# A change to a kernel

A Trainium2 kernel in raw Bass. Each change is traced through the code before it is run; then its result is given, and at the end why.

## The inputs

From the reference program:

~~~python
D_MODEL = 1024
BATCH = 1
SEQ = 1024
DEPTH = 1
CHUNK = 64
D_MIX = D_MODEL
D_CONV = D_MIX // 2
CONV_GROUPS = 8
CONV_WIDTH = 31
HEAD_DIM = 64
N_HEADS = (D_MIX - D_CONV) // HEAD_DIM
N_KV = 2
GROUP = N_HEADS // N_KV
WINDOW = 128
WINDOW_CHUNKS = WINDOW // CHUNK
IN_COLS = 2 * D_CONV + N_HEADS * HEAD_DIM + 2 * N_KV * HEAD_DIM
N_EXPERTS = 32
TOP_K = 4
D_FF = D_MODEL
SWIGLU_LIMIT = 7.0
SWIGLU_ALPHA = 1.702
EXPERT_BLOCK = 128
EPS = 1e-5
kernel_name = "hybrid_conformer_swa_sink_moe_block"
_drawn_inputs = setup_inputs
def setup_inputs(seed: int = 0) -> dict:
    key = jax.random.key(seed)
    ks = jax.random.split(key, 20)
    f32 = jnp.float32
    nrm = lambda k, shape, s: jax.random.normal(k, shape, f32) * s
    return {
        "x": nrm(ks[0], (BATCH, SEQ, D_MODEL), 1.0),
        "norm1_g": 1.0 + nrm(ks[1], (D_MODEL,), 0.02),
        "w_in": nrm(ks[2], (D_MODEL, IN_COLS), D_MODEL ** -0.5),
        "conv_w": nrm(ks[3], (CONV_WIDTH, D_CONV), CONV_WIDTH ** -0.5),
        "conv_b": nrm(ks[4], (D_CONV,), 0.02),
        "conv_ln_g": 1.0 + nrm(ks[5], (D_CONV,), 0.02),
        "conv_ln_b": nrm(ks[6], (D_CONV,), 0.02),
        "q_norm_g": 1.0 + nrm(ks[7], (HEAD_DIM,), 0.02),
        "k_norm_g": 1.0 + nrm(ks[8], (HEAD_DIM,), 0.02),
        "sinks": nrm(ks[9], (N_HEADS,), 1.0),
        "w_out": nrm(ks[10], (D_MIX, D_MODEL), D_MIX ** -0.5),
        "norm2_g": 1.0 + nrm(ks[11], (D_MODEL,), 0.02),
        "router_w": nrm(ks[12], (D_MODEL, N_EXPERTS), D_MODEL ** -0.5),
        "router_b": nrm(ks[13], (N_EXPERTS,), 0.01),
        "w1": nrm(ks[14], (N_EXPERTS, D_MODEL, 2 * D_FF), D_MODEL ** -0.5),
        "b1": nrm(ks[15], (N_EXPERTS, 2 * D_FF), 0.02),
        "w2": nrm(ks[16], (N_EXPERTS, D_FF, D_MODEL), D_FF ** -0.5),
        "b2": nrm(ks[17], (N_EXPERTS, D_MODEL), 0.02),
    }
def setup_inputs(seed=0):
    import zlib
    import numpy as np
    out = dict(_drawn_inputs(seed))
    spreads = {}
    factors = {'q_norm_g': 6.055, 'k_norm_g': 3.577, 'sinks': 4.121, 'b1': 5.498, 'b2': 6.289}
    for name, (base, spread) in spreads.items():
        noise = np.random.default_rng([zlib.crc32(name.encode()), seed]).standard_normal(out[name].shape)
        drawn = base * np.exp(spread * noise) if base else spread * noise
        out[name] = __import__('jax').numpy.asarray(drawn.astype(out[name].dtype))
    for name, factor in factors.items():
        out[name] = (out[name] * factor).astype(out[name].dtype)
    return out
~~~

## The kernel

This version passes the check below. Parts that the changes do not touch are left out, as marked.

~~~python
from contextlib import ExitStack
import numpy as np
import concourse.bass as bass
from concourse import mybir
P = 128
SEQ, D = 1024, 1024
NT = SEQ // P
KD = D // P
D_CONV, WIDTH = 512, 31
CT = D_CONV // P
PAD = WIDTH - 1
HD, NH, NKV = 64, 8, 2
GROUP = NH // NKV
QKV = NH * HD + 2 * NKV * HD
CHUNK = 64
WIN = 3 * CHUNK
NE, TOPK, FF = 32, 4, 1024
MT = FF // P
SLOTS = 256
WIDTHS = [128, 136, 144, 152, 176, 192, 256]
TQ = 64
QMAX = NE + SEQ * TOPK // SLOTS
QROW = D // 4 + NE
# ... lines 24 to 26 left out
HALF = 512
BANK_PAIRS = ((0, 2), (1, 3))
def hybrid_block(nc, x, norm1_g, w_in, conv_w, conv_b, conv_ln_g, conv_ln_b, q_norm_g, k_norm_g, sinks,
                 w_out, norm2_g, router_w, router_b, w1, b1, w2, b2, out):
    f32, bf16, i32, u32 = mybir.dt.float32, mybir.dt.bfloat16, mybir.dt.int32, mybir.dt.uint32
    ALU, ACT, AX = mybir.AluOpType, mybir.ActivationFunctionType, mybir.AxisListType
    ds = bass.ds
    x2 = x.rearrange("b s d -> (b s) d")
# ... lines 35 to 40 stand in the diff
            return ctx.enter_context(nc.sbuf_tensor(name, shape, dt))
        def sem(name):
            return ctx.enter_context(nc.semaphore(name))
        KW = 256
        arena = sb("arena", [P, 184 * KW + 192])
        def part(kib, *shape):
            at = int(kib * KW)
            n = int(np.prod(shape))
            flat = arena[:, at:at + n]
            if len(shape) == 1:
                return flat
            if len(shape) == 2:
                return flat.rearrange("p (a b) -> p a b", a=shape[0])
            return flat.rearrange("p (a b c) -> p a b c", a=shape[0], b=shape[1])
        w1_sb = part(0, KD, 2 * FF)
        w2_sb = part(64, MT, D)
        xT = part(96, KD, SLOTS)
        act = part(104, MT, SLOTS)
        yT = part(112, KD, SLOTS)
        g1 = part(120, 2, SLOTS)
        sg = part(122, 2, SLOTS)
        l1 = part(124, 2, SLOTS)
        tt = part(126, 2, SLOTS)
        gath = part(128, 2, ROW)
# ... lines 65 to 71 stand in the diff
        sq = part(2.5, QKV - NKV * HD)
        qn = part(5, GROUP + 1, NKV, HD)
        qT = part(7.5, GROUP, P)
        S = part(9.5, NH, WIN)
        prob = part(15.5, NH, SLOTS)
        PTc = part(23.5, NH, P)
        PTp = part(27.5, NH, CHUNK)
        w_qkv = part(32, KD, QKV)
        sigb = part(56, 2, HALF)
        valb = part(60, 2, HALF)
        w_cv = part(64, KD, 2 * D_CONV)
        w_o = part(64, KD, D)
        uT = part(96, KD, SEQ)
        hb = part(96, 4, D)
        vrow = part(112, 2, ROW)
        zT = part(128, CT, PAD + SEQ)
        sqT = part(56, CT, HALF)
        xh = part(128, 2, D)
        vT = part(136, KD, P)
        sqx = part(24, D)
# ... lines 92 to 100 left out
        b2_rows = part(160, D)
        ident = sb("ident", [P, P])
# ... lines 103 to 151 left out
        tabI = sb("tabI", [P, 3 * TQ + 4], i32)
# ... lines 153 to 155 left out
        idx_next = sb("idx_next", [P, 2], i32)
        first_rows = sb("first_rows", [2, 2], i32)
        idx_pass = sb("idx_pass", [P, 2], i32)
        idx_cur = sb("idx_cur", [P, 2], i32)
        gate_cur = sb("gate_cur", [P, 2])
        gsel = sb("gsel", [P, 2, 4])
        gate_pass = sb("gate_pass", [P, 2])
# ... lines 163 to 168 stand in the diff
        lnv = sb("lnv", [P, 2, NT // 2])
        lnr = sb("lnr", [P, 2, NT // 2])
        b1c = sb("b1c", [P, 2 * MT])
        G1, G2, CB, LG, LB, QG, KG, CW = 0, 8, 16, 20, 24, 28, 29, 32
        def col(c):
            return cols[:, c:c + 1]
        bank = [ctx.enter_context(nc.psum_tensor(f"bank{b}", [P, HALF], f32)) for b in range(8)]
        x_in = [sem(f"x_in{t}") for t in range(NT)]
        wcv_in, wqkv_in, wo_in = [sem(f"wcv_in{i}") for i in range(2)], sem("wqkv_in"), sem("wo_in")
        first_tap, gate_mm, val_mm, rden_ready, s_clear = (
            sem(n) for n in ("first_tap", "gate_mm", "val_mm", "rden_ready", "s_clear"))
        rows_in, small_in = sem("rows_in"), sem("small_in")
        xh_in = [sem(f"xh_in{i}") for i in range(2)]
        b2_in, ident_ready, consts = sem("b2_in"), sem("ident_ready"), sem("consts")
        cols_mm, cols_done, b1_mm, b1_done = sem("cols_mm"), sem("cols_done"), sem("b1_mm"), sem("b1_done")
        xsq, xss, xrs, u_ready = sem("xsq"), sem("xss"), sem("xrs"), sem("u_ready")
        ut_mm, ut_act, ut_dve = sem("ut_mm"), sem("ut_act"), sem("ut_dve")
        glu_mm, glu_ev, z_ready = sem("glu_mm"), sem("glu_ev"), sem("z_ready")
        q_mm, kv_mm, q_ev, kv_ev = sem("q_mm"), sem("kv_mm"), sem("q_ev"), sem("kv_ev")
        hss, hrs, qn_ready = sem("hss"), sem("hrs"), sem("qn_ready")
        qt_mm, qt_ev, s_mm, s_ev = sem("qt_mm"), sem("qt_ev"), sem("s_mm"), sem("s_ev")
        m_ready, e_ready, p_ready = sem("m_ready"), sem("e_ready"), sem("p_ready")
        pt_mm, pt_ev, o_mm, o_ev = sem("pt_mm"), sem("pt_ev"), sem("o_mm"), sem("o_ev")
        conv_done, mean_mm, cen_done, csq_done, var_mm = (sem(n) for n in (
            "conv_done", "mean_mm", "cen_done", "csq_done", "var_mm"))
        lvar, lrs, ln_mm, cn_done, mix_ready = (sem(n) for n in ("lvar", "lrs", "ln_mm", "cn_done", "mix_ready"))
        wo_mm, h_half, h_ready, h_sq, h_rs, v_ready = (sem(n) for n in (
            "wo_mm", "h_half", "h_ready", "h_sq", "h_rs", "v_ready"))
        vt_mm, vt_ev, lg_mm, lg_neg, eg_ready, gate_ready, mask_ready, lt_mm, lt_ev, fold_ready = (
            sem(n) for n in ("vt_mm", "vt_ev", "lg_mm", "lg_neg", "eg_ready", "gate_ready", "mask_ready", "lt_mm", "lt_ev",
                             "fold_ready"))
        y_ready = sem("y_ready")
        row_out = [sem(f"row_out{i}") for i in range(2)]
        h_out = [sem(f"h_out{i}") for i in range(4)]
        rank_mm, diag_ready, tab_mm, tab_ready = (sem(n) for n in ("rank_mm", "diag_ready", "tab_mm", "tab_ready"))
        w1_in = [sem(f"w1_in{c}") for c in range(2)]
        w2_in = [sem(f"w2_in{c}") for c in range(2)]
        oh_ready, idx_mm, idx_ready = sem("oh_ready"), sem("idx_mm"), sem("idx_ready")
        gath_in = [sem(f"gath_in{h}") for h in range(2)]
        first_tok_ready = sem("first_tok_ready")
        quad_in, g2_in, spots_ready, spread_mm, idx_q_ready = (sem(n) for n in (
            "quad_in", "g2_in", "spots_ready", "spread_mm", "idx_q_ready"))
        xt_mm, xt_ev, cur_ready = sem("xt_mm"), sem("xt_ev"), sem("cur_ready")
# ... lines 212 to 218 stand in the diff
        ATTN = range(NT)
        EARLY, UNITS = 2, 2 * CT
        def unit_of(s):
            return EARLY + s if EARLY + s < UNITS else None
        block = ctx.enter_context(nc.Block())
        def store_rows(sp, t):
            sp.wait_ge(h_ready, t + 1)
            sp.dma_start(out2[t * P:(t + 1) * P, :], hb[:, t % 4, :]).then_inc(h_out[t % 4], 16)
            sp.wait_ge(gate_ready, t + 1)
            sp.dma_start(rows_d[t * P:(t + 1) * P, :], vrow[:, t % 2, :]).then_inc(row_out[t % 2], 16)
        def expert(w, e):
            return w[e] if isinstance(e, int) else w[ds(e, 1), :, :].rearrange("e a b -> (e a) b")
        def load_w1(sp, c, e):
            src = expert(w1, e)
            for side in range(2):
                lo = side * FF + c * HALF
                sp.dma_start(w1_sb[:, :, lo:lo + HALF],
                             src[:, lo:lo + HALF].rearrange("(k p) n -> p k n", p=P)).then_inc(w1_in[c], 16)
        def load_w2(sp, c, e):
            src = expert(w2, e)
            sp.dma_start(w2_sb[:, :, c * HALF:(c + 1) * HALF],
                         src[:, c * HALF:(c + 1) * HALF].rearrange("(k p) n -> p k n", p=P)).then_inc(w2_in[c], 16)
# ... lines 241 to 246 stand in the diff
                return v.rearrange("(r c) -> r c", r=n)
            as_rows = [(rows30[0:8, :], rows(norm1_g, 8)), (rows30[8:16, :], rows(norm2_g, 8)),
                       (rows30[16:20, :], rows(conv_b, 4)), (rows30[20:24, :], rows(conv_ln_g, 4)),
                       (rows30[24:28, :], rows(conv_ln_b, 4)),
                       (rows30[28:29, 0:HD], rows(q_norm_g, 1)), (rows30[28:29, HD:P], rows(q_norm_g, 1)),
                       (rows30[29:30, 0:HD], rows(k_norm_g, 1)), (rows30[29:30, HD:P], rows(k_norm_g, 1)),
                       (rows_cw[0:WIDTH, :], conv_w)]
            assert len(as_rows) == N_ROWS
            for dst, src in as_rows:
                sp.dma_start(dst, src).then_inc(rows_in, 16)
            for t in range(NT):
                sp.dma_start(xin[:, t, :], x2[t * P:(t + 1) * P, :]).then_inc(x_in[t], 16)
            for i, (lo, n) in enumerate(((0, P), (P, D_CONV - P))):
                for side in range(2):
                    at = side * D_CONV + lo
# ... lines 262 to 266 left out
            for g in range(NKV):
                lo = D_CONV + g * GROUP * HD
                sp.dma_start(w_o[g * HD:(g + 1) * HD, CT:KD, :],
                             w_out[lo:lo + GROUP * HD, :].rearrange("(j p) n -> p j n", p=HD)).then_inc(wo_in, 16)
            sp.wait_ge(conv_done, 2)
            sp.dma_start(g2_row, norm2_g.rearrange("(o n) -> o n", o=1).to_broadcast([P, D])).then_inc(g2_in, 16)
# ... lines 273 to 294 left out
            sp.wait_ge(tab_ready, 1)
            n_pass = sp.value_load(tabI[0:1, 3 * TQ:3 * TQ + 1], min_val=NE, max_val=QMAX)
            with sp.Fori(1, n_pass) as q:
                e = sp.value_load(tabI[0:1, ds(q, 1)], min_val=0, max_val=NE - 1)
# ... lines 299 to 306 stand in the diff
        def mixed_bank(t):
            return 6 if t == 0 else 2 * (t % 2)
        def older_bank(s):
            return 5 if s == NT - 1 else 2
        def o_bank(s):
            return 4 if s == NT - 1 else 3
        def gather_first(pool):
            pool.wait_ge(idx_ready, 1)
            pool.sem_inc(pool_past, 1)
            for h in range(2):
                pool.indirect_dma_start(out=gath[:, h, :], out_offset=None, in_=rows_d,
                                        in_offset=bass.IndirectOffsetOnAxis(ap=idx_next[:, h:h + 1], axis=0)
                                        ).then_inc(gath_in[h], 16)
        def gather_quads(pool, groups):
            pool.sem_inc(pool_past, 1)
            for g in groups:
# ... lines 323 to 332 stand in the diff
            def link(ins):
                own[0] += 1
                ins.then_inc(pool_own, 1)
                pool.wait_ge(pool_own, own[0])
            def rsqrt_mean(dst, src, n, done):
                w = src.shape[-1]
                link(pool.tensor_scalar(src, src, 1.0 / n, EPS, ALU.mult, ALU.add))
                pool.tensor_tensor(dst, src, mhalf[:, 0:w], ALU.pow).then_inc(done, 1)
            link(pool.memset(ident[:], 0.0))
            link(pool.affine_select(out=ident[:], in_=ident[:], compare_op=ALU.not_equal, fill=1.0, base=0,
                                    pattern=[[-1, P]], channel_multiplier=1))
            pool.sem_inc(ident_ready, 1)
            link(pool.memset(mhalf[:, 0:16], -0.5))
            link(pool.memset(zT[:, :, 0:PAD], 0.0))
            for t in range(NT):
                pool.wait_ge(xss, t + 1)
                rsqrt_mean(rs[:, 0, t:t + 1], ss[:, 0, t:t + 1], D, xrs)
# ... lines 350 to 365 left out
            pool.sem_inc(consts, 1)
            def glu(i):
                pool.wait_ge(glu_ev, 2 * (i + 1))
                c, h = divmod(i, 2)
                pool.tensor_tensor(zT[:, c, PAD + h * HALF:PAD + (h + 1) * HALF], sigb[:, i % 2, :],
                                   valb[:, i % 2, :], ALU.mult).then_inc(z_ready, 1)
# ... lines 372 to 389 left out
            for t in range(NT):
                pool.wait_ge(h_sq, t + 1)
                rsqrt_mean(rs[:, 2, t:t + 1], ss[:, 2, t:t + 1], D, h_rs)
            for i in range(2):
                pool.wait_ge(row_out[i], 16 * (NT // 2))
            gather_first(pool)
            for i in range(4):
                pool.wait_ge(h_out[i], 16 * (NT // 4))
# ... lines 398 to 423 stand in the diff
            def sigmoids():
                for m in range(MT):
                    a.wait_ge(g1_ready, q8 + m + 1)
# ... lines 427 to 466 stand in the diff
            def link(ins):
                own[0] += 1
                ins.then_inc(act_own, 1)
                a.wait_ge(act_own, own[0])
            def rows(v, n):
                return v.rearrange("(r c) -> r c", r=n)
            small = [(rows_b1, b1.rearrange("e (m c) -> (e m) c", c=P).rearrange("(g r) c -> r g c", r=P)),
                     (rw[:], router_w.rearrange("(k p) e -> p k e", p=P)),
                     (sink[:], rows(sinks, 1).to_broadcast([P, NH])),
                     (rb[:], rows(router_b, 1).to_broadcast([P, NE]))]
# ... lines 477 to 482 left out
            def take_uT(g):
                h, k = divmod(g, KD)
                a.wait_ge(ut_mm, g + 1)
                a.activation(uT[:, k, h * HALF:(h + 1) * HALF], bank[6][:], ACT.Copy, scale=col(G1 + k)
# ... lines 487 to 489 left out
            for dst, src in small:
                a.dma_start(dst, src).then_inc(small_in, 16)
# ... lines 492 to 498 left out
            def take_gate(i, src):
                if i >= 2:
                    a.wait_ge(z_ready, i - 1)
                a.activation(sigb[:, i % 2, :], src[:], ACT.Sigmoid).then_inc(glu_ev, 1)
            def take_val(i, src):
                a.activation(valb[:, i % 2, :], src[:], ACT.Copy).then_inc(glu_ev, 1)
            def tap_zero(i):
                c, h = divmod(i, 2)
                a.wait_ge(z_ready, i + 1)
                a.activation(cT[:, c, h * HALF:(h + 1) * HALF], zT[:, c, h * HALF:(h + 1) * HALF], ACT.Identity,
                             scale=col(CW + c * WIDTH), bias=col(CB + c)).then_inc(first_tap, 1)
# ... lines 510 to 514 left out
            def take_q(s):
                a.wait_ge(q_mm, s + 1)
                a.activation(qs[:, 0:HALF], bank[4][:], ACT.Copy)
                a.activation(sq[:, 0:HALF], bank[4][:], ACT.Square).then_inc(q_ev, 1)
            def take_kv(s):
# ... lines 520 to 524 left out
                a.activation(vv[:, s, :], bank[5][:, P:2 * P], ACT.Copy).then_inc(kv_ev, 1)
# ... lines 526 to 530 left out
            def take_scores(s):
# ... lines 532 to 535 left out
                lo = CHUNK if s == 0 else 0
                for n, b in enumerate(BANK_PAIRS[0] + BANK_PAIRS[1]):
                    a.wait_ge(s_mm, 4 * s + n + 1)
                    src = bank[b][:, 0:2 * WIN].rearrange("p (h w) -> p h w", h=2)
                    a.activation(S[0:CHUNK, 2 * b:2 * b + 2, lo:2 * CHUNK], src[0:CHUNK, :, lo:2 * CHUNK], ACT.Copy,
                                 scale=HD ** -0.5)
                    a.activation(S[CHUNK:P, 2 * b:2 * b + 2, CHUNK:], src[CHUNK:P, :, CHUNK:], ACT.Copy,
                                 scale=HD ** -0.5).then_inc(s_ev, 1)
# ... lines 544 to 558 left out
            def take_PT(s):
                for g in range(NKV):
                    a.wait_ge(pt_mm, 3 * s + g + 1)
                    a.activation(PTc[:, g * GROUP:(g + 1) * GROUP, :],
                                 bank[g][:].rearrange("p (j q) -> p j q", j=GROUP), ACT.Copy).then_inc(pt_ev, 1)
# ... lines 564 to 570 left out
            def squares(h):
                if h == 1:
                    a.wait_ge(var_mm, 1)
                for c in range(CT):
                    a.wait_ge(cen_done, CT * h + c + 1)
                    a.activation(sqT[:, c, :], cT[:, c, h * HALF:(h + 1) * HALF], ACT.Square).then_inc(csq_done, 1)
            def swish(h):
                for c in range(CT):
                    a.wait_ge(cn_done, CT * h + c + 1)
                    src = cT[:, c, h * HALF:(h + 1) * HALF]
                    a.activation(src, src, ACT.Silu, bias=col(LB + c), scale=col(LG + c)).then_inc(mix_ready, 1)
# ... lines 582 to 622 left out
            def take_vT(t, sides=(0, 1)):
                if t >= 1:
                    a.wait_ge(lt_mm, t)
                for b in sides:
                    a.wait_ge(vt_mm, 2 * t + b + 1)
                    a.activation(vT[:, 4 * b:4 * b + 4, :], bank[4 + b][:].rearrange("p (k q) -> p k q", k=4),
                                 ACT.Copy).then_inc(vt_ev, 1)
            def take_lT(t):
                a.wait_ge(lt_mm, t + 1)
                a.activation(lgT[:], bank[6][:, 0:P], ACT.Copy).then_inc(lt_ev, 1)
            def gate_exp(t):
                a.wait_ge(lg_neg, t + 1)
                a.activation(eg[:], lg[:], ACT.Exp, bias=gs[:, 0:1]).then_inc(eg_ready, 1)
# ... lines 636 to 655 left out
            for h in range(2):
                a.wait_ge(gath_in[h], 16)
                a.activation(first_tok[:, h, :].rearrange("p (k q r) -> p q k r", k=KD, q=4),
                             gath[:, h, :].rearrange("p (q c) -> p q c", q=4)[:, :, 0:D // 4]
                             .rearrange("p q (k r) -> p q k r", k=KD), ACT.Copy
                             ).then_inc(first_tok_ready, 1)
            for i in range(2):
                a.wait_ge(h_out[i], 16 * (NT // 4))
            for i in range(4):
                a.wait_ge(xt_mm, i + 1)
                for k in (2 * i, 2 * i + 1):
# ... lines 667 to 672 stand in the diff
                over = a.value_load(tabI[0:1, ds(q + 64, 1)])
                act_pass(a, q, over)
        OWN = 32
        def take_codes(v):
            return v.tensor_copy(idf[:], bank[6][:, 0:4])
        def take_idx(v, dst):
            codes = idf[:].rearrange("p (h c) -> p c h", c=2)
            return v.scalar_tensor_tensor(dst, codes[:, 0], float(P), codes[:, 1], ALU.mult, ALU.add)
        def dve_pass(v, q, e, e_next, prep, one_hots):
            q8 = v.snap(q * 8)
            q32 = v.snap(q * OWN)
            own = [0]
            def link(ins):
                own[0] += 1
                ins.then_inc(dve_loop, 1)
                v.wait_ge(dve_loop, q32 + own[0])
            link(v.tensor_copy(b1c[:], b1T[:, ds(e * (2 * MT), 2 * MT)]))
            def hidden_a(m):
                r = m % 2
                if m >= 2:
                    v.wait_ge(act_ready, q8 + (m - 1))
                v.wait_ge(hid_mm, q8 + m + 1)
                v.tensor_scalar(g1[:, r, :], bank[r][:, 0:SLOTS], b1c[:, m:m + 1], LIMIT, ALU.add, ALU.min
                                ).then_inc(g1_ready, 1)
                v.tensor_scalar(l1[:, r, :], bank[r][:, SLOTS:], b1c[:, MT + m:MT + m + 1], LIMIT + 1.0,
                                ALU.add, ALU.min).then_inc(hid_free, 1)
            def hidden_b(m):
                r = m % 2
                v.wait_ge(sg_ready, q8 + m + 1)
                own[0] += 1
                v.tensor_tensor(tt[:, r, :], g1[:, r, :], sg[:, r, :], ALU.mult).then_inc(dve_loop, 1)
                v.wait_ge(dve_loop, q32 + own[0])
                v.sem_inc(sg_free, 1)
                v.scalar_tensor_tensor(act[:, m, :], l1[:, r, :], 1.0 - LIMIT, tt[:, r, :], ALU.max, ALU.mult
                                       ).then_inc(act_ready, 1)
            link(prep(rank[:, :, ds(e_next, 1)].rearrange("p t o -> p (t o)"), baseB[:, ds(q + 1, 1)]))
            one_hots()
            hidden_a(0)
            for m in range(1, MT):
                hidden_a(m)
                if m < MT - 1:
                    hidden_b(m - 1)
                if m == MT - 2:
                    hidden_b(m)
                if m == 2:
                    v.wait_ge(idx_mm, q + 2)
                    link(take_codes(v))
                    link(take_idx(v, idxf[:]))
                    link(v.tensor_copy(idx_pass[:], idx_next[:]))
                    v.tensor_copy(idx_next[:], idxf[:]).then_inc(idx_ready, 1)
# ... lines 723 to 738 stand in the diff
                if g % 2 == 1:
# ... lines 740 to 754 stand in the diff
            own = [0]
            def link(ins):
                own[0] += 1
                ins.then_inc(dve_own, 1)
                v.wait_ge(dve_own, own[0])
# ... lines 760 to 762 left out
            def norm_x(t):
                v.wait_ge(xrs, t + 1)
                v.tensor_scalar(xin[:, t, :], xin[:, t, :], rs[:, 0, t:t + 1], None, ALU.mult).then_inc(u_ready, 1)
            def take_uT(g):
                h, k = divmod(g, KD)
                v.wait_ge(ut_mm, g + 1)
                v.tensor_scalar(uT[:, k, h * HALF:(h + 1) * HALF], bank[7][:], col(G1 + k), None, ALU.mult
# ... lines 770 to 796 left out
            v.tensor_scalar_add(b1v[:, :, MT:], b1v[:, :, MT:], 1.0).then_inc(b1_done, 1)
# ... lines 798 to 804 left out
            def tap(c, lo, hi, j):
                v.wait_ge(first_tap, 2 * c + hi)
                lo, n = lo * HALF, (hi - lo) * HALF
# ... lines 808 to 810 left out
                if c == CT - 1 and j == WIDTH - 1:
                    v.sem_inc(conv_done, 1)
# ... lines 813 to 817 left out
            def norm_qk(s, blocks):
# ... lines 819 to 829 left out
                v.tensor_tensor(qn[:, GROUP], qs[:, HALF:HALF + P].rearrange("p (g d) -> p g d", g=NKV),
                                r[:, NH:10].unsqueeze(2).to_broadcast([P, NKV, HD]), ALU.mult).then_inc(qn_ready, 1)
# ... lines 832 to 849 left out
            def rescale(h):
                v.wait_ge(ln_mm, h + 1)
                v.wait_ge(cen_done, CT * (h + 1))
                for c in range(CT):
                    t_ = cT[:, c, h * HALF:(h + 1) * HALF]
                    v.tensor_tensor(t_, t_, bank[4][:], ALU.mult).then_inc(cn_done, 1)
# ... lines 856 to 883 left out
            def residual(t, sides=(0, 1)):
# ... lines 885 to 887 left out
                for b in sides:
                    v.wait_ge(wo_mm, 2 * t + b + 1)
                    v.tensor_tensor(hb[:, t % 4, b * HALF:(b + 1) * HALF], bank[mixed_bank(t) + b][:],
                                    xh[:, t % 2, b * HALF:(b + 1) * HALF], ALU.add).then_inc(h_ready if b else h_half, 1)
            def norm_v(t):
# ... lines 893 to 897 left out
                src = hb[:, t % 4, :].rearrange("p (k q r) -> p q k r", k=KD, q=4)
# ... lines 899 to 903 left out
            def route(t):
# ... lines 905 to 921 left out
                v.tensor_scalar(vrow[:, t % 2, :].rearrange("p (q c) -> p q c", q=4)[:, :, D // 4:],
                                gg[:].unsqueeze(1).to_broadcast([P, 4, NE]), gs[:, 2:3], None, ALU.mult).then_inc(gate_ready, 1)
# ... lines 924 to 957 left out
            take_idx(v, idx_next[:]).then_inc(idx_ready, 1)
# ... lines 959 to 977 left out
            link(v.tensor_reduce(t1(OWN_KEY), hits, AX.X, ALU.add))
            v.tensor_scalar(t1(OWN_CIRC), t1(OWN_KEY), qcol[:], 1.0 / P, ALU.subtract, ALU.mult)
            link(v.tensor_scalar(hits, keys, t1(OWN_KEY), None, ALU.is_lt))
            link(v.tensor_reduce(t1(AT), hits, AX.X, ALU.add))
            link(v.tensor_scalar(hits, circ, t1(OWN_CIRC), None, ALU.is_equal))
            v.tensor_reduce(t1(RUN), hits, AX.X, ALU.add)
            link(v.tensor_tensor(t1(WRAP), t1(OWN_CIRC), tier[:, 0:1], ALU.add))
            link(v.scalar_tensor_tensor(t1(PACK), t1(WRAP), float(P), t1(RUN), ALU.mult, ALU.add))
            link(v.tensor_scalar(t1(TIER), t1(WRAP), float(len(WIDTHS)), -float(len(WIDTHS)), ALU.is_ge, ALU.mult))
            link(v.tensor_tensor(t1(TIER), t1(TIER), t1(WRAP), ALU.add))
            link(v.tensor_scalar(place[:], iota_c[:, 0:TQ], t1(AT), None, ALU.is_equal))
            for i, c in enumerate((EXPERT, TIER, PACK, BASE)):
                last = v.tensor_scalar(diag[:, i * TQ:(i + 1) * TQ], place[:], t1(c), None, ALU.mult)
            last.then_inc(diag_ready, 1)
            v.wait_ge(tab_mm, 1)
            v.tensor_copy(tabI[:, 0:3 * TQ], bank[1][:, 0:3 * TQ])
            v.tensor_copy(baseB[:], bank[1][:, 3 * TQ:4 * TQ])
            v.tensor_scalar(tabI[:, 3 * TQ + 1:3 * TQ + 2], wraps[:], 0.0, 1.0, ALU.is_gt, ALU.add)
            v.tensor_scalar(tabI[:, 3 * TQ:3 * TQ + 1], dead[:], -1.0, float(P), ALU.mult, ALU.add).then_inc(tab_ready, 1)
# ... lines 997 to 1002 stand in the diff
            link(v.tensor_tensor(rka[:], rka[:], nE[:].unsqueeze(1).to_broadcast([P, NT, NE]), ALU.add))
# ... lines 1004 to 1009 stand in the diff
            n_pass = v.value_load(tabI[0:1, 3 * TQ:3 * TQ + 1], min_val=NE, max_val=QMAX)
            with v.Fori(0, n_pass) as q:
                e = v.value_load(tabI[0:1, ds(q, 1)])
                e_next = v.value_load(tabI[0:1, ds(q + 1, 1)])
                dve_pass(v, q, e, e_next, prep, one_hots)
        def pe_pass(pe, q, n, slots_to_tokens):
            mm = pe.matmul
            q2, q4, q8 = pe.snap(q * 2), pe.snap(q * 4 + 4), pe.snap(q * 8)
            q16, q32 = pe.snap(q * 16 + 16), pe.snap(q * 32 + 32)
            for m in range(MT):
                if m % 4 == 0:
                    pe.wait_ge(w1_in[m // 4], q32)
                pe.wait_ge(hid_free, q8 + m + 1)
                for side in range(2):
                    lo = side * FF + m * P
                    for k in range(KD):
                        if m == 0 and side == 0 and k == 0:
                            pe.wait_ge(xt_ev, q4)
                        last = mm(bank[m % 2][:, side * SLOTS:side * SLOTS + n],
                                  w1_sb[:, k, lo:lo + P], xT[:, k, 0:n],
                                  start=k == 0, stop=k == KD - 1)
                last.then_inc(hid_mm, 1)
# ... lines 1032 to 1064 stand in the diff
                    pe.wait_ge(yt_ev, q2)
                for m in ms:
                    if b == 0:
                        pe.wait_ge(act_ready, q8 + m + 1)
                    last = mm(bank[4 + b][:], act[:, m, 0:P], w2_sb[:, m, b * HALF:(b + 1) * HALF],
                              start=m == 0, stop=m == MT - 1)
                if MT - 1 in ms:
                    last.then_inc(yt_mm, 1)
            if n == P:
                down_rows(0, range(MT))
                down_rows(1, range(MT))
                return
            down(0, range(MT - 1))
# ... lines 1078 to 1090 stand in the diff
            pe.wait_ge(ident_ready, 1)
            pe.wait_ge(rows_in, 16 * N_ROWS)
            pe.transpose(bank[4][:, 0:30], rows30[0:30, :], ident[0:30, 0:30])
            for c in range(CT):
                last = pe.transpose(bank[4][:, CW + c * WIDTH:CW + (c + 1) * WIDTH], rows_cw[0:WIDTH, c * P:(c + 1) * P],
                                    ident[0:WIDTH, 0:WIDTH])
            last.then_inc(cols_mm, 1)
            def trans_u(h):
                pe.wait_ge(u_ready, 4 * (h + 1))
                for g in range(h * KD, (h + 1) * KD):
                    if g >= 2:
                        pe.wait_ge(ut_act if g % 2 == 0 else ut_dve, g // 2)
                    for t in range(4):
                        last = pe.transpose(bank[6 + g % 2][:, t * P:(t + 1) * P],
                                            xin[:, 4 * h + t, (g % KD) * P:(g % KD + 1) * P], ident[:])
                    last.then_inc(ut_mm, 1)
            def gated(i, side, dst):
                c, h = divmod(i, 2)
                lo = side * D_CONV + c * P
# ... lines 1110 to 1113 left out
            for i in range(EARLY):
# ... lines 1115 to 1122 left out
                pe.wait_ge(ut_act, KD // 2 * (i + 1))
                pe.wait_ge(ut_dve, KD // 2 * (i + 1))
# ... lines 1125 to 1155 left out
            def trans_q(s):
# ... lines 1157 to 1164 left out
                pe.transpose(bank[7][:, 0:P], flat[:, GROUP, :], ident[:]).then_inc(qt_mm, 1)
# ... lines 1166 to 1207 left out
            def out_half(t, part_, sides=(0, 1), ins=range(CT)):
# ... lines 1209 to 1221 left out
                for b in sides:
                    for i in ins:
                        src = (aT if part_ == 0 else cT)[:, i, t * P:(t + 1) * P]
# ... lines 1225 to 1293 left out
            def fold_logits(u):
                pe.wait_ge(lt_ev, u + 1)
                mm(bank[6][:, P:P + NE], lgT[:], fold[:], start=True, stop=True).then_inc(lg_mm, 1)
# ... lines 1297 to 1378 left out
            def first_x(i, h):
                if i >= 2 and h == 0:
                    pe.wait_ge(xt_ev, i - 1)
                for k in (2 * i, 2 * i + 1):
                    at = (k % 2) * SLOTS + h * P
                    last = pe.transpose(bank[6 + i % 2][:, at:at + P], first_tok[:, h, k * P:(k + 1) * P], ident[:])
                if h == 1:
                    last.then_inc(xt_mm, 1)
            for h in range(2):
# ... lines 1388 to 1390 left out
                if h == 0:
                    keep_busy(3)
                    pe.wait_ge(diag_ready, 1)
                    mm(bank[1][:, 0:4 * TQ], ones_f[:], diag[:], start=True, stop=True).then_inc(tab_mm, 1)
# ... lines 1395 to 1400 stand in the diff
            done = pe.alloc_register("passes_done")
            pe.reg_mov(done, 0)
            with pe.Fori(0, n_laps) as lap:
                lap_base = pe.snap(lap * (len(WIDTHS) * P))
                def passes(length, n):
                    with pe.Fori(0, length):
                        q = pe.snap(done, min_val=0, max_val=QMAX - 1)
                        pe_pass(pe, q, n, slots_to_tokens)
                        pe.reg_add(done, done, 1)
                for i, n in enumerate(WIDTHS):
                    first = pe.snap(done, min_val=0, max_val=QMAX)
                    entry = pe.value_load(tabI[0:1, ds(first + 2 * TQ, 1)])
                    entry = pe.snap(entry - lap_base)
# ... lines 1414 to 1419 stand in the diff
    import concourse.bacc as bacc
    from concourse.bass_utils import run_bass_kernel_spmd
    nc = bacc.Bacc("TRN2", target_bir_lowering=False, num_devices=1)
    arrays, args = {}, []
    for name in _INS:
        a = np.ascontiguousarray(inputs[name])
        arrays[f"in_{name}"] = a
        args.append(nc.dram_tensor(f"in_{name}", a.shape, mybir.dt.from_np(a.dtype), kind="ExternalInput").ap())
    out = nc.dram_tensor("out", (1, SEQ, D), mybir.dt.float32, kind="ExternalOutput").ap()
# ... lines 1429 to 1431 left out
~~~

## The check

Each version is built for the chip and then run in the instruction-level simulator with its race detector on. The run must end, and the outputs must be finite and agree with the reference within bounds. A version can fail by a data race, a semaphore race, a deadlock, NaN or inf, wrong values, a read of memory that it has not written, or a refusal by the build. The simulator fills memory that was never written with NaN and refuses most reads of bytes that still belong to an earlier tile.

## Change 1, to the kernel above

~~~diff
--- before.py
+++ after.py
@@ -35,6 +35,7 @@
     out2 = out.rearrange("b s d -> (b s) d")
     rows_d = nc.dram_tensor("token_rows", [SEQ, ROW], f32, kind="Internal").ap()
     quads_d = rows_d.rearrange("s (q c) -> (s q) c", q=4)
+    out_quads = out2.rearrange("s (q c) -> (s q) c", q=4)
     with ExitStack() as ctx:
         ctx.enter_context(nc.allow_non_contiguous_dma(reason="small constants"))
         def sb(name, shape, dt=f32):
@@ -65,7 +66,9 @@
         gath_q = part(128, 8, QROW)
         first_tok = part(120, 2, D)
         g2_row = part(140, D)
-        ytok = part(144.5, 2, D)
+        y_quads = part(144.5, 8, D // 4)
+        y_turned = part(164.5, 8, D // 4)
+        ytok = part(172.5, D)
         zeros = part(140, D)[0:2, :]
         onehot = part(152.5, 1024).bitcast(bf16).rearrange("p (t s) -> p t s", t=NT)
         qs = part(0, QKV - NKV * HD)
@@ -163,6 +166,11 @@
         idxf = sb("idxf", [P, 2])
         spots = sb("spots", [P, 2, 4])
         idx_q = sb("idx_q", [P, 8], i32)
+        idx_q_pass = sb("idx_q_pass", [P, 8], i32)
+        idx_q_cur = sb("idx_q_cur", [P, 8], i32)
+        gate_q_pass = sb("gate_q_pass", [P, 8])
+        gate_q_cur = sb("gate_q_cur", [P, 8])
+        b2c = sb("b2c", [P, KD])
         copies = sb("copies", [P, P])
         quad = sb("quad", [P, 4])
         quad_id = sb("quad_id", [P, 1])
@@ -212,7 +220,8 @@
         hid_mm, hid_free, g1_ready, sg_ready, sg_free, act_ready = (sem(n) for n in (
             "hid_mm", "hid_free", "g1_ready", "sg_ready", "sg_free", "act_ready"))
         y_mm, yT_ev, yt_mm, yt_ev = sem("y_mm"), sem("yT_ev"), sem("yt_mm"), sem("yt_ev")
-        added = [sem(f"added{i}") for i in range(2)]
+        added, landed, turned, quads_ready, b2c_in = (sem(n) for n in (
+            "added", "landed", "turned", "quads_ready", "b2c_in"))
         pool_past = sem("pool_past")
         dve_own, act_own, pool_own, dve_loop = sem("dve_own"), sem("act_own"), sem("pool_own"), sem("dve_loop")
         N_ROWS, N_SMALL = 10, 4
@@ -241,6 +250,7 @@
         def load_b2(sp, e):
             src = b2[e:e + 1, :] if isinstance(e, int) else b2[ds(e, 1), :]
             sp.dma_start(b2_rows, src.to_broadcast([P, D])).then_inc(b2_in, 16)
+            sp.dma_start(b2c[:], src.rearrange("o (p d) -> (o p) d", d=KD)).then_inc(b2c_in, 16)
         @block.sync
         def _(sp):
             def rows(v, n):
@@ -299,8 +309,8 @@
                 for c in range(2):
                     sp.wait_ge(hid_mm, q * MT + (4 * c + 4 - MT))
                     load_w1(sp, c, e)
+                sp.wait_ge(y_mm, q * KD)
                 for c in range(2):
-                    sp.wait_ge(y_mm, q * KD + (4 * c + 4 - KD))
                     load_w2(sp, c, e)
                 sp.wait_ge(y_ready, q)
                 load_b2(sp, e)
@@ -323,10 +333,16 @@
                 pool.indirect_dma_start(out=gath_q[:, g, :], out_offset=None, in_=quads_d,
                                         in_offset=bass.IndirectOffsetOnAxis(ap=idx_q[:, g:g + 1], axis=0)
                                         ).then_inc(quad_in, 16)
-        def add_rows(pool, h, rows):
-            n = rows.shape[0]
-            pool.indirect_dma_start(out=out2, out_offset=bass.IndirectOffsetOnAxis(ap=idx_cur[0:n, h:h + 1], axis=0),
-                                    in_=rows, in_offset=None, compute_op=ALU.add).then_inc(added[h], 16)
+        def add_rows(pool):
+            pool.sem_inc(pool_past, 1)
+            pool.indirect_dma_start(out=out2, out_offset=bass.IndirectOffsetOnAxis(ap=idx_cur[:, 0:1], axis=0),
+                                    in_=ytok, in_offset=None, compute_op=ALU.add).then_inc(added, 16)
+        def add_quads(pool, groups):
+            pool.sem_inc(pool_past, 1)
+            for g in groups:
+                pool.indirect_dma_start(out=out_quads,
+                                        out_offset=bass.IndirectOffsetOnAxis(ap=idx_q_cur[:, g:g + 1], axis=0),
+                                        in_=y_quads[:, g, :], in_offset=None, compute_op=ALU.add).then_inc(added, 16)
         @block.gpsimd
         def _(pool):
             own = [0]
@@ -398,26 +414,31 @@
             link(pool.memset(zeros, 0.0))
             for i in range(2):
                 pool.indirect_dma_start(out=out2, out_offset=bass.IndirectOffsetOnAxis(ap=first_rows[:, i:i + 1], axis=0),
-                                        in_=zeros, in_offset=None, compute_op=ALU.add).then_inc(added[i], 16)
+                                        in_=zeros, in_offset=None, compute_op=ALU.add).then_inc(added, 16)
             pool.wait_ge(tab_ready, 1)
             n_pass = pool.value_load(tabI[0:1, 3 * TQ:3 * TQ + 1], min_val=NE, max_val=QMAX)
+            sent = pool.alloc_register("sent")
+            pool.reg_mov(sent, 32)
             with pool.Fori(0, n_pass) as q:
+                pool.wait_ge(added, pool.snap(sent, min_val=32, max_val=32 + 128 * QMAX))
+                pool.sem_inc(landed, 1)
                 over = pool.value_load(tabI[0:1, ds(q + TQ, 1)])
                 pool.wait_ge(idx_q_ready, q + 1)
                 for i in range(4):
                     pool.wait_ge(hid_mm, q * 8 + 5 + i)
                     gather_quads(pool, (2 * i, 2 * i + 1))
-                pool.wait_ge(y_ready, q + 1)
-                for i in range(2):
-                    pool.wait_ge(added[i], q * 16 + 16)
-                pool.sem_inc(pool_past, 1)
-                add_rows(pool, 0, ytok[:, 0, :])
                 with pool.If(over < 1):
-                    add_rows(pool, 1, zeros)
+                    pool.wait_ge(y_ready, q + 1)
+                    add_rows(pool)
+                    pool.reg_add(sent, sent, 16)
                 with pool.Else():
-                    add_rows(pool, 1, ytok[:, 1, :])
-            for i in range(2):
-                pool.wait_ge(added[i], n_pass * 16 + 16)
+                    for i in range(4):
+                        pool.wait_ge(quads_ready, q * 4 + (i + 2))
+                        if i >= 1:
+                            pool.wait_ge(hid_mm, q * 8 + (8 + i))
+                        add_quads(pool, (2 * i, 2 * i + 1))
+                    pool.reg_add(sent, sent, 128)
+            pool.wait_ge(added, pool.snap(sent, min_val=32, max_val=32 + 128 * QMAX))
         def act_pass(a, q, over):
             q8 = a.snap(q * 8)
             q2 = a.snap(q * 2)
@@ -427,40 +448,40 @@
                     a.wait_ge(sg_free, q8 + m + 1)
                     a.activation(sg[:, m % 2, :], g1[:, m % 2, :], ACT.Sigmoid, scale=ALPHA).then_inc(sg_ready, 1)
             def take_yT(d):
+                if d == 0:
+                    a.wait_ge(b2c_in, q * 16 + 16)
+                    a.wait_ge(turned, q + 1)
                 a.wait_ge(y_mm, q8 + d + 1)
-                a.activation(yT[:, d, :], bank[2 + d % 2][:, 0:SLOTS], ACT.Copy).then_inc(yT_ev, 1)
-            def take_y(b):
-                a.wait_ge(yt_mm, q2 + b + 1)
-                if b == 0:
-                    a.wait_ge(cur_ready, q + 1)
-                    for i in range(2):
-                        a.wait_ge(added[i], q * 16 + 16)
-                lo = b * HALF
-                a.activation(ytok[:, 0, lo:lo + HALF], bank[4 + b][:], ACT.Copy, scale=gate_cur[:, 0:1])
-                a.activation(ytok[:, 1, lo:lo + HALF], bank[7][:], ACT.Copy, scale=gate_cur[:, 1:2]
-                             ).then_inc(yt_ev, 1)
+                a.activation(yT[:, d, :], bank[2 + d % 2][:, 0:SLOTS], ACT.Identity, bias=b2c[:, d:d + 1]).then_inc(yT_ev, 1)
+            def weigh_quads():
+                a.wait_ge(cur_ready, q + 1)
+                a.wait_ge(turned, q + 2)
+                for g in range(8):
+                    last = a.activation(y_quads[:, g, :].rearrange("p (i d) -> p d i", d=KD),
+                                        y_turned[:, g, :].rearrange("p (d i) -> p d i", d=KD), ACT.Copy,
+                                        scale=gate_q_cur[:, g:g + 1])
+                    if g % 2 == 1:
+                        last.then_inc(quads_ready, 1)
             def take_rows(b):
                 a.wait_ge(yt_mm, q2 + b + 1)
                 a.sem_inc(y_mm, KD // 2)
                 if b == 0:
                     a.wait_ge(cur_ready, q + 1)
-                    for i in range(2):
-                        a.wait_ge(added[i], q * 16 + 16)
-                a.activation(ytok[:, 0, b * HALF:(b + 1) * HALF], bank[4 + b][:], ACT.Copy,
+                a.activation(ytok[:, b * HALF:(b + 1) * HALF], bank[4 + b][:], ACT.Copy,
                              scale=gate_cur[:, 0:1]).then_inc(yt_ev, 1)
-                a.sem_inc(yT_ev, KD // 2)
             with a.If(over < 1):
                 sigmoids()
+                a.sem_inc(yT_ev, KD)
                 take_rows(0)
                 take_rows(1)
+                a.sem_inc(quads_ready, 4)
             with a.Else():
                 sigmoids()
-                for d in range(6):
+                a.sem_inc(yt_mm, 2)
+                a.sem_inc(yt_ev, 2)
+                for d in range(KD):
                     take_yT(d)
-                take_y(0)
-                take_yT(6)
-                take_yT(7)
-                take_y(1)
+                weigh_quads()
         @block.scalar
         def _(a):
             own = [0]
@@ -667,6 +688,7 @@
                     last = a.activation(xT[:, k, :], bank[6 + i % 2][:, (k % 2) * SLOTS:(k % 2 + 1) * SLOTS], ACT.Copy)
                 last.then_inc(xt_ev, 1)
             a.sem_inc(yT_ev, 2)
+            a.sem_inc(quads_ready, 1)
             a.wait_ge(tab_ready, 1)
             n_pass = a.value_load(tabI[0:1, 3 * TQ:3 * TQ + 1], min_val=NE, max_val=QMAX)
             with a.Fori(0, n_pass) as q:
@@ -723,16 +745,24 @@
                     v.tensor_tensor(spots[:], idxf[:].unsqueeze(2).to_broadcast([P, 2, 4]),
                                     quad[:].unsqueeze(1).to_broadcast([P, 2, 4]), ALU.mult).then_inc(spots_ready, 1)
                 if m == 3:
-                    v.wait_ge(spread_mm, q + 1)
+                    v.wait_ge(spread_mm, q + 2)
+                    link(v.tensor_copy(idx_q_pass[:], idx_q[:]))
                     v.tensor_scalar(idx_q[:], bank[6][:, 16:24], 4.0, quad_id[:], ALU.mult, ALU.add
                                     ).then_inc(idx_q_ready, 1)
-                if m == 4:
-                    for i in range(2):
-                        v.wait_ge(added[i], q * 16 + 16)
+                if m == 6:
+                    v.wait_ge(landed, q + 1)
                     v.tensor_copy(idx_cur[:], idx_pass[:])
+                    v.tensor_copy(idx_q_cur[:], idx_q_pass[:])
+                    v.tensor_copy(gate_q_cur[:], gate_q_pass[:])
                     link(v.tensor_copy(gate_cur[:], gate_pass[:]))
                     v.sem_inc(cur_ready, 1)
             hidden_b(MT - 1)
+            def turn_y(d):
+                v.wait_ge(yT_ev, q8 + d + 3)
+                return v.transpose(y_turned[:, :, d * 32:(d + 1) * 32], yT[:, d, :].rearrange("p (g r) -> p g r", r=32))
+            v.wait_ge(quads_ready, q * 4 + 1)
+            for d in range(KD // 2):
+                turn_y(d)
             v.wait_ge(quad_in, q * 128 + 128)
             for g in range(8):
                 ins = v.transpose(xT[:, :, g * 32:(g + 1) * 32], gath_q[:, g, 0:D // 4].rearrange("p (k r) -> p k r", k=KD))
@@ -740,15 +770,20 @@
                     ins.then_inc(xt_ev, 1)
             link(v.tensor_tensor(gsel[:], gath_q[:, :, ds(e_next + D // 4, 1)].rearrange("p (h g) o -> p h (g o)", h=2),
                                  quad[:].unsqueeze(1).to_broadcast([P, 2, 4]), ALU.mult))
-            link(v.tensor_reduce(gate_pass[:], gsel[:], AX.X, ALU.add))
+            v.tensor_reduce(gate_pass[:], gsel[:], AX.X, ALU.add)
+            link(v.tensor_copy(gate_q_pass[:], gath_q[:, :, ds(e_next + D // 4, 1)].rearrange("p g o -> p (g o)")))
             v.sem_inc(dve_loop, OWN - own[0])
-            v.wait_ge(b2_in, q * 16 + 16)
+            for d in range(KD // 2, KD):
+                last = turn_y(d)
+            last.then_inc(turned, 1)
+            q16 = v.snap(q * 16 + 16)
+            v.wait_ge(b2c_in, q16)
+            v.wait_ge(b2_in, q16)
             for b in range(2):
                 v.wait_ge(yt_ev, q * 2 + b + 1)
-                for h in range(2):
-                    y = ytok[:, h, b * HALF:(b + 1) * HALF]
-                    last = v.scalar_tensor_tensor(y, b2_rows[:, b * HALF:(b + 1) * HALF], gate_cur[:, h:h + 1], y,
-                                                  ALU.mult, ALU.add)
+                y = ytok[:, b * HALF:(b + 1) * HALF]
+                last = v.scalar_tensor_tensor(y, b2_rows[:, b * HALF:(b + 1) * HALF], gate_cur[:, 0:1], y,
+                                              ALU.mult, ALU.add)
             last.then_inc(y_ready, 1)
         @block.vector
         def _(v):
@@ -997,6 +1032,12 @@
             for h in range(2):
                 v.wait_ge(gath_in[h], 16)
             link(v.tensor_copy(gate_pass[:], gath[:, :, D // 4:D // 4 + 1].rearrange("p h o -> p (h o)")))
+            link(take_idx(v, idxf[:]))
+            v.tensor_tensor(spots[:], idxf[:].unsqueeze(2).to_broadcast([P, 2, 4]),
+                            quad[:].unsqueeze(1).to_broadcast([P, 2, 4]), ALU.mult)
+            v.tensor_tensor(gsel[:], gate_pass[:].unsqueeze(2).to_broadcast([P, 2, 4]),
+                            quad[:].unsqueeze(1).to_broadcast([P, 2, 4]), ALU.mult).then_inc(spots_ready, 1)
+            v.sem_inc(turned, 1)
             v.sem_inc(hid_free, 2)
             v.sem_inc(sg_free, 2)
             link(v.tensor_tensor(rka[:], tokid[:].unsqueeze(2).to_broadcast([P, NT, NE]), pos[:], ALU.subtract))
@@ -1004,6 +1045,9 @@
             link(v.tensor_tensor(rkd[:], pos[:], rka[:], ALU.subtract))
             link(v.tensor_tensor(rkd[:], rkd[:], Mf[:], ALU.mult))
             link(v.tensor_tensor(rank[:], rka[:], rkd[:], ALU.add))
+            v.wait_ge(spread_mm, 1)
+            v.tensor_copy(gate_q_pass[:], bank[3][:, 8:16])
+            link(v.tensor_scalar(idx_q[:], bank[3][:, 0:8], 4.0, quad_id[:], ALU.mult, ALU.add))
             for i in range(4):
                 v.wait_ge(h_out[i], 16 * (NT // 4))
             v.wait_ge(tab_ready, 1)
@@ -1032,33 +1076,23 @@
                 if m == 1:
                     slots_to_tokens(q + 2)
                 if m == 3:
-                    pe.wait_ge(spots_ready, q + 1)
+                    pe.wait_ge(spots_ready, q + 2)
                     mm(bank[6][:, 16:24], copies[:], spots[:].rearrange("p h g -> p (h g)"), start=True,
                        stop=True).then_inc(spread_mm, 1)
             def down(d, ms):
                 if 0 in ms:
-                    if d % 4 == 0:
-                        pe.wait_ge(w2_in[d // 4], q16)
+                    if d == 0:
+                        for c in range(2):
+                            pe.wait_ge(w2_in[c], q16)
                     pe.wait_ge(yT_ev, q8 + d + 1)
                 for m in ms:
                     if d == 0 or (d == 1 and m == MT - 1):
                         pe.wait_ge(act_ready, q8 + m + 1)
                     last = mm(bank[2 + d % 2][:, 0:n],
-                              w2_sb[:, m, d * P:(d + 1) * P], act[:, m, 0:n],
+                              w2_sb[:, m, :].rearrange("p (c d) -> p d c", d=KD)[:, d, :], act[:, m, 0:n],
                               start=m == 0, stop=m == MT - 1)
                 if MT - 1 in ms:
                     last.then_inc(y_mm, 1)
-            def trans_y(d):
-                pe.wait_ge(yT_ev, q8 + d + 3)
-                if d == 0:
-                    pe.wait_ge(yt_ev, q2)
-                if d == 4:
-                    pe.wait_ge(yt_ev, q2 + 1)
-                c = (d % 4) * P
-                pe.transpose(bank[4 + d // 4][:, c:c + P], yT[:, d, 0:P], ident[:])
-                last = pe.transpose(bank[7][:, c:c + P], yT[:, d, P:], ident[:])
-                if d % 4 == 3:
-                    last.then_inc(yt_mm, 1)
             def down_rows(b, ms):
                 if 0 in ms:
                     pe.wait_ge(w2_in[b], q16)
@@ -1078,13 +1112,8 @@
             down(1, range(MT - 1))
             down(0, [MT - 1])
             down(1, [MT - 1])
-            for d in range(2, 6):
+            for d in range(2, KD):
                 down(d, range(MT))
-                trans_y(d - 2)
-            down(6, range(MT))
-            down(7, range(MT))
-            for d in range(4, KD):
-                trans_y(d)
         @block.tensor
         def _(pe):
             mm = pe.matmul
@@ -1395,6 +1424,10 @@
             for h in range(2):
                 first_x(2, h)
             pe.wait_ge(tab_ready, 1)
+            pe.wait_ge(spots_ready, 1)
+            for i, src in enumerate((spots, gsel)):
+                last = mm(bank[3][:, 8 * i:8 * i + 8], copies[:], src[:].rearrange("p h g -> p (h g)"), start=True, stop=True)
+            last.then_inc(spread_mm, 1)
             n_laps = pe.value_load(tabI[0:1, 3 * TQ + 1:3 * TQ + 2], min_val=1, max_val=2)
             for h in range(2):
                 first_x(3, h)
@@ -1414,6 +1447,7 @@
                     with pe.If(entry < (i + 1) * P):
                         length = pe.snap(entry - i * P, min_val=1, max_val=QMAX)
                         passes(length, n)
+            pe.sem_inc(hid_mm, 4)
 _INS = ["x", "norm1_g", "w_in", "conv_w", "conv_b", "conv_ln_g", "conv_ln_b", "q_norm_g", "k_norm_g", "sinks",
         "w_out", "norm2_g", "router_w", "router_b", "w1", "b1", "w2", "b2"]
 def kernel(**inputs):
~~~

### Trace

1. Hunks in order.
- `out_quads`: a DRAM view of `out2`.
- Arena: `y_quads` 144.5 to 152.5 KiB, `y_turned` 164.5 to 172.5, `ytok` 172.5 to 176.5.
- Six small tensors, 160 data bytes per partition: `idx_q_pass`, `idx_q_cur`, `gate_q_pass`, `gate_q_cur`, `b2c`. That is five names, 4*8*4+8*4 bytes.
- Semaphores: one `added`, plus `landed`, `turned`, `quads_ready`, `b2c_in`.
- SP: loads `b2c`; waits for full `y_mm` before both w2 halves.
- Pool: register `sent`, `add_rows`, `add_quads`.
- ACT: `take_yT` with bias, `weigh_quads`, changed increments.
- DVE: `turn_y`, pass/cur copies, `ytok` 2-D.
- DVE and PE prologue: first `spots`, `gsel`, bank 3 columns 0:16.
- PE: strided w2 in `down`, `trans_y` removed, `hid_mm` +4 at the end.

2. Is the column layout consistent? `down(d)` uses w2 columns `(c d)` with d=KD, so output partition c of bank `2 + d % 2` is model column 8c+d. `b2c[p,d]` = b2[8p+d], which matches the bias. The 32x32 transpose puts yT[32Q+i, d, 32g+s] at y_turned[32Q+s, g, 32d+i], column 256Q+8i+d. `weigh_quads` writes it to position 8i+d of quad Q. The index is `4*token + quad_id`; the existing gather un-turns blocks the same way, with partition 32Q+s for slot 32g+s. The layout agrees.

3. Are indices and gates of the right pass? The prologue makes `idx_q` for pass 0. In pass 0, m=3 copies it to `idx_q_pass` under a link, then writes tokens of pass 1. At m=6 it goes to `idx_q_cur`. `gate_q_pass` comes from bank 3 columns 8:16 at first, later from `gath_q[:, :, e_next + D // 4]`, and is copied at the next m=6. Each is one pass behind, as needed.

4. Spread counts. `spots_ready` is 1 after the prologue and q+2 after m=2 of pass q; PE waits `q + 2`. `spread_mm` is likewise 1 then q+2. PE waits `spots_ready` 1 before `first_x(3, h)`; DVE reaches that increment after `gath_in`, which Pool alone supplies, so ACT's later `xt_mm` wait closes no cycle. Bank 3 is next written by `down(1)`, behind `down(0)`'s `act_ready`, itself after DVE's bank 3 reads.

5. `added` is shared by several DMAs: can a partial count pass? It starts at 32 from the zero rows, `sent`=32. After a narrow pass 48, after a wide pass +128 for 8 DMAs. The waits name the exact total issued, so only full completion meets them; the Trainium skill's page on DMA makes the full count the landing signal. Pass q's head wait therefore covers all of q-1, and `landed` becomes q+1.

6. What does `landed` protect? DVE at m=6 waits `landed, q + 1` before overwriting `idx_cur` and `idx_q_cur`. ACT writes `ytok` or `y_quads` only after `cur_ready, q + 1`, which follows it. DVE's `ytok` update in pass q also comes after m=6. Source and offset reuse are ordered.

7. `turned` and `yT_ev`. `turned` starts at 1. Wide pass 0: ACT waits 1, writes d=0 to 7, `yT_ev` goes 2 to 10; DVE waits 3 to 10, then sets `turned` 2, and `weigh_quads` waits 2. Pass 5: ACT waits 6; DVE waits 43 to 50. PE's `down(2)` waits q8+3, take_yT(0), so the bank 2 reuse is safe. In a narrow pass `a.sem_inc(yT_ev, KD)` gives the eight counts, and DVE turns old yT.

8. Does a narrow pass 0 read unwritten yT? yT is 112 to 120 KiB; `uT` (96 to 128) and `vrow` (112 to 121) filled it earlier. The bytes are written, and the turned result is not used.

9. `ytok` in a wide pass: ACT adds 2 to `yt_ev`, and DVE computes b2*gate + old `ytok`. If pass 0 is wide, the bytes 172.5 to 176.5 come from an earlier occupant; the lines placing `xin`, `aT`, `cT` are left out, so this cannot be decided. The result is never sent, since the wide branch uses `y_quads`, but a NaN there would be visible.

10. `quads_ready` starts at 1 with 4 per pass. Pool waits 4q+2 to 4q+5, the four increments of that pass. DVE waits 4q+1 before rewriting `y_turned`, so the previous weighing has ended. Narrow adds 4 after `take_rows`.

11. Pool waits `hid_mm` q8+9, +10, +11 in a wide pass: deadlock? These need PE's m=0 to 2 of pass q+1. DVE serves them before its m=6 wait for `landed` q+2, and ACT is free after `weigh_quads`. The SP loads in the loop need only `y_mm`, earlier `hid_mm` and the `y_ready` of earlier passes. Last pass of N: 8N+3 is needed, and `pe.sem_inc(hid_mm, 4)` gives 8N+4. No cycle appears.

12. Mixed incrementers of `yt_mm`: PE in narrow, ACT in wide. PE's narrow increments of q+1 need `act_ready`, hence ACT sigmoids of q+1, after ACT's wide increment in program order. ACT waited for the previous narrow ones. A wait has one source set.

13. `b2c` reload for q waits `y_ready, q`; DVE raises it after turning d=7 of pass q-1, so ACT's bias reads have ended. DVE waits `b2c_in` every pass, so two loads never share the count. w2: the strided read touches both halves, `down(0)` waits for both, and SP waits `y_mm, q * KD` before either. Narrow passes supply 4+4 to `y_mm` from ACT after `yt_mm`.

14. Do concurrent quad adds collide? The DMA page warns that overlapping accumulates lose updates. Each slot of a pass names its own token, by the rank order the old two-half add also relied on; 4*token+quad is distinct over eight groups. Across passes the head wait orders them.

15. Operand rules: ACT reads PSUM with a [P,1] SBUF bias; DVE transposes 32x32 within SBUF; the quad DMA rows are contiguous; Pool touches no PSUM. Gate zero covers columns n to 255 of banks 2 and 3, whose old bytes were read before too.

16. Weighing: nothing printed fails. The riskiest new access is the add from `y_quads` with `idx_q_cur` overlapping the next pass, closed by `v.wait_ge(landed, q + 1)` and the `sent` total. Residual risks are the arena occupants at 164.5 to 176.5 KiB and the builder of `copies`, both in left-out lines. The forecast is a pass.

Verdict before the run: it passes the check (chance of passing: 80 in 100).

### Result

The version passed the check. It also gave the right result on a Trainium2 chip.

## Why change 1 passed

A near version failed with a semaphore race:

~~~text
SemaphoreRace: DVE (I-3008) waits for semaphore $220 yt_ev >= 35, which can be met by Activation (I-1293) (incremented it to 35) and also by Activation (I-1302) (incremented it to 38): on hardware the wait may pass after either.
~~~

From that version to this one:

~~~diff
--- before.py
+++ after.py
@@ -471,13 +471,13 @@
                              scale=gate_cur[:, 0:1]).then_inc(yt_ev, 1)
             with a.If(over < 1):
+                sigmoids()
                 a.sem_inc(yT_ev, KD)
-                sigmoids()
                 take_rows(0)
                 take_rows(1)
                 a.sem_inc(quads_ready, 4)
             with a.Else():
+                sigmoids()
                 a.sem_inc(yt_mm, 2)
                 a.sem_inc(yt_ev, 2)
-                sigmoids()
                 for d in range(KD):
                     take_yT(d)
~~~

The easiest break is `yt_ev`. DVE waits `v.wait_ge(yt_ev, q * 2 + b + 1)` in every pass, wide ones included, and there ACT raises it with a bare `a.sem_inc(yt_ev, 2)` that waits for no matmul. ACT must not raise it for the next pass while DVE can still be at this pass's wait, unless that increment is ordered after the ones the wait counts.

`sigmoids()` ahead of the increment prevents that. It waits `a.wait_ge(g1_ready, q8 + m + 1)`, and DVE sends those increments in pass q, after its `yt_ev` waits of pass q-1 in program order.

In the near version the increment stood before `sigmoids()`. The message fits: 35 is 2*17+1, DVE's first wait of pass 17. The jump to 38 is an increment by 2 from 36, likely the wide branch of pass 18. The increment to 35 is likely `take_rows(0)` of a narrow pass 17. After `take_rows(1)` and `a.sem_inc(quads_ready, 4)` nothing held ACT back from pass 18 until `sigmoids()`, so either increment could meet the wait.

The deciding rule, that a wait must not be meetable by an unordered later increment, comes from the message; the ordering comes from the code. The narrow branch's `a.sem_inc(yT_ev, KD)` moved behind `sigmoids()` too; its old place alone was not run. The simulator pass and the chip result are separate evidence, and both are good.

The trace in hindsight. The forecast was right, but the deciding order was not closed. Step 9 only notes that ACT adds 2 to `yt_ev`, and step 12 tests `yt_mm` alone. Neither asks whether ACT can raise `yt_ev` for pass q+1 before DVE's wait of pass q; `sigmoids()` standing first answers it. Step 7 likewise counts `yT_ev` in a narrow pass without its order.

Step 1 is false in "Six small tensors": five are added, and the 160 bytes are right.

Steps 9 and 16 left the arena occupants open, and step 16 left `copies` open; the pass shows no fault there on this input. Steps 14 and 15 lean on rank-order and masking lines that are not printed.

To carry over. When a branch replaces a semaphore's real producer with a bare `sem_inc`, check that something the waiting engine does after its previous wait comes before that increment on the incrementing engine, or that the increment is ordered after those the previous wait counted; matching totals do not show this.
